# A change to a kernel

A Trainium2 kernel in raw Bass. Each change is traced through the code before it is run; then its result is given, and at the end why.

## The inputs

From the reference program:

~~~python
D_MODEL = 1024
BATCH = 1
SEQ = 256
DEPTH = 2
N_MIXERS = 2
HEAD_DIM = 64
N_HEADS = D_MODEL // HEAD_DIM
N_RWKV = (DEPTH + 1) // 2
N_MOBA = DEPTH // 2
DECAY_LORA = max(32, int(round(1.8 * D_MODEL ** 0.5 / 32)) * 32)
AAA_LORA = max(32, int(round(1.8 * D_MODEL ** 0.5 / 32)) * 32)
GATE_LORA = max(32, int(round(0.6 * D_MODEL ** 0.8 / 32)) * 32)
GN_EPS = HEAD_DIM * 1e-5
MOBA_BLOCK = 256
MOBA_TOPK = 3
Q_CHUNK = 128
ROPE_THETA = 10000.0
D_FF = -(-8 * D_MODEL // (3 * 256)) * 256
ALPHA = (2 * DEPTH) ** 0.25
BETA = (8 * DEPTH) ** -0.25
LN_EPS = 1e-5
DEPTH_2 = 4
N_MIXERS_2 = 3
N_A_LAYERS = (DEPTH_2 + 2) // 3
N_B_LAYERS = (DEPTH_2 + 1) // 3
N_C_LAYERS = DEPTH_2 // 3
RMS_EPS = 1e-6
CONV_W = 3
NA_HEAD_DIM = 64
NA_HEADS = D_MODEL // NA_HEAD_DIM
GRID_W = 64
NA_MAX_ROWS = 8
NA_COLS = 16
NA_QCOLS = 16
NA_SPAN = NA_QCOLS + NA_COLS
HYENA_ORDER = 2
HYENA_BANDS = 16
HYENA_EMB = 1 + 2 * HYENA_BANDS
HYENA_FILTER_HIDDEN = 64
HYENA_DECAY_TARGET = 1e-2
def setup_inputs(seed=0):
    out = dict(first_inputs(seed))
    for name, value in second_inputs(seed + 1).items():
        if name != "x":
            out[name + "_2"] = value
    return out
def setup_inputs(seed=0):
    import zlib
    import numpy as np
    out = dict(_drawn_inputs(seed))
    spreads = {}
    factors = {'rwkv_w1': 3.936,
     'rwkv_w2': 3.85,
     'rwkv_a0': 2.766,
     'rwkv_k_k': 3.86,
     'rwkv_gn_b': 5.739,
     'b_q_norm_g_2': 8.0,
     'b_k_norm_g_2': 8.0,
     'b_rpb_2': 36.557,
     'c_short_b_2': 6.875,
     'c_f_b1_2': 8.0,
     'c_f_b2_2': 8.0,
     'c_f_freq_2': 8.0}
    for name, (base, spread) in spreads.items():
        noise = np.random.default_rng([zlib.crc32(name.encode()), seed]).standard_normal(out[name].shape)
        drawn = base * np.exp(spread * noise) if base else spread * noise
        out[name] = __import__('jax').numpy.asarray(drawn.astype(out[name].dtype))
    for name, factor in factors.items():
        out[name] = (out[name] * factor).astype(out[name].dtype)
    return out
~~~

## The kernel

This version passes the check below. Parts that the changes do not touch are left out, as marked.

~~~python
from contextlib import ExitStack, contextmanager
import numpy as np
import concourse.bass as bass
from concourse import mybir
F32 = mybir.dt.float32
F32R = mybir.dt.float32r
BF16 = mybir.dt.bfloat16
U32 = mybir.dt.uint32
ALU = mybir.AluOpType
ACT = mybir.ActivationFunctionType
AX_X = mybir.AxisListType.X
P = 128
SEQ, D = 256, 1024
TT, KT = SEQ // P, D // P
HEADS, HD = 16, 64
# ... lines 16 to 26 left out
CH = 64
STEPS = (2, 4, 8, 16, 32)
UNITS = 2 * TT
# ... lines 30 to 42 left out
LAYERS = ("rwkv", "ffn", "moba", "ffn", "conv", "ffn", "near", "ffn", "hyena", "ffn", "conv", "ffn")
# ... lines 44 to 56 left out
        before = dict(self.count)
# ... lines 58 to 65 left out
def program(nc, A, out, layers=LAYERS):
# ... lines 67 to 72 left out
    def scope(*tensors):
        with ExitStack() as s:
            return [s.enter_context(nc.sbuf_tensor(n, shape, (dtype or [F32])[0])) for n, shape, *dtype in tensors]
# ... lines 76 to 79 left out
    [ART] = scope(("ar_turned", [P, 2, KT, SEQ]))
    [RHS] = scope(("rhs_rw", [P, TT, 2, KT, HD]))
    ah, al = keep("operand_hi", [P, KT, SEQ], F32R), keep("operand_lo", [P, KT, SEQ], F32R)
    tok = keep("token_scratch", [P, TT, D])
# ... lines 84 to 90 stand in the diff
    stat = keep("stat", [P, 64])
    mom = keep("moments", [P, TT, 2])
    rstd = keep("rstd", [P, 32])
    acc = ctx.enter_context(nc.psum_tensor("acc", [P, 4, 512], F32))
    aux = ctx.enter_context(nc.psum_tensor("aux", [P, 4, 512], F32))
    with ExitStack() as s:
        def rwkv(name, shape, dtype=F32):
            return s.enter_context(nc.sbuf_tensor(name, shape, dtype))
        [TM] = scope(("t_rw", [P, TT, 2, KT, CH]))
        [YF] = scope(("y_rw", [P, TT, D]))
        R, K, V = rwkv("r_rw", [P, TT, D]), rwkv("k_rw", [P, TT, D]), rwkv("v_rw", [P, TT, D])
        IC = rwkv("iclr_rw", [P, TT, D])
        KK = rwkv("kk_rw", [P, TT, D])
        DEC, TMP = scope(("decay_rw", [P, TT, D]), ("tmp_rw", [P, TT, D]))
        AKRK = rwkv("akrk_rw", [P, TT, 2, KT, 2, CH])
        VEC, L1, L2, LW, LA, MU = scope(
# ... lines 107 to 114 stand in the diff
        BTT = rwkv("b_turned", [P, KT, SEQ])
        [FM] = scope(("transition_rw", [P, 2, KT, HD]))
        KTT = rwkv("k_turned", [P, KT, SEQ])
        G2 = rwkv("g2_rw", [P, D])
        G2b = rwkv("g2b_rw", [GLORA - P, D])
        SG, SGb = rwkv("sg_rw", [P, SEQ]), rwkv("sgb_rw", [GLORA - P, SEQ])
        DCOL = rwkv("decay_col", [P, KT, 3])
        KEEP = rwkv("keep_masks", [P, 2, CH])
        I64 = rwkv("ident_64", [P, CH])
# ... lines 124 to 130 stand in the diff
    MIX = [TMP[:].rearrange("p t (k n) -> p (t k) n", n=SEQ), KK[:].rearrange("p t (k n) -> p (t k) n", n=SEQ)]
    HH, HL, SILU, HM, FIRSTG = scope(
        ("hidden_hi", [P, FK, SEQ], F32R), ("hidden_lo", [P, FK, SEQ], F32R),
        ("silu_ff", [P, 2, TT, 256]), ("hidden_ff", [P, 2, TT, 256]), ("first_rms_gain", [P, D]))
    with ExitStack() as s:
# ... lines 136 to 145 left out
        [BIAS] = scope(("bias_at", [P, HEADS, BIAS_W]))
        [BIASL] = scope(("bias_lo", [P, HEADS, BIAS_W], F32R))
    OH, OL, CT, ZT, CV, YT = scope(
        ("conv_hi", [P, KT, SEQ], F32R), ("conv_lo", [P, KT, SEQ], F32R), ("c_conv", [P, KT, SEQ]),
        ("z_conv", [P, KT, SEQ]), ("conv_out", [P, KT, SEQ]), ("y_conv", [P, KT, SEQ]))
    HV, HX1, HX2, HF, EO2, FR, WIN, SKIP, STAGE, DFT, DFTP, DTMP, IDFT, EMBT, FW, FW3, TAPS3, FCOL, H1, ARG, ONES, COL, SGN, NCOL = scope(
# ... lines 152 to 161 left out
    HCV = tok[:].rearrange("p b (k n) -> p b k n", n=SEQ)
# ... lines 163 to 165 left out
    w_used = [sem(f"w_used{s}") for s in range(SLOTS)]
    m = {n: sem(n) for n in (
        "x_in", "x2_in", "rwkv_in", "vec_in", "gn_in", "consts_in", "res_in", "ln_in", "moba_in", "causal_in", "near_in", "bias_in", "bias_masked", "bias_hi_ready", "ident_r_set", "hyena_in", "rev2_in", "fw3_built",
        "halves_set", "presets", "ones_set", "identb_set", "causal_set", "bias_ready",
# ... lines 170 to 178 stand in the diff
        "silu_ready", "hidden_ready", "hidden_turned", "hidden_hi", "hidden_lo", "hidden_last",
        "in_done", "qk_square", "qk_summed", "qk_done", "qk_turned", "qk_copied", "scores_ready", "max_ready", "probs_ready", "probs_normed",
        "probs_turned", "probs_copied_a", "probs_copied_v", "o_ready",
        "c_done", "z_done", "y_done", "conv_hi_done", "conv_lo_done",
# ... lines 183 to 194 left out
    def ps(b):
        return acc[:, b, :] if b < 4 else aux[:, b - 4, :]
    def heads_of(b):
        return ps(b).rearrange("p (k n) -> p k n", k=KT)
    def half_of(s):
        return slice(s * CH, (s + 1) * CH)
    def chunk(t, s):
        return slice(t * P + s * CH, t * P + (s + 1) * CH)
    def head(e, kt):
        return slice((2 * kt + e) * HD, (2 * kt + e + 1) * HD)
    def nth(q, at=None):
        n = q // SLOTS + 1
        return n if at is None else at[0] * (at[1] // SLOTS) + n
# ... lines 208 to 235 left out
    def _(pe):
        due = Tally(pe)
# ... lines 238 to 246 left out
        def block_tokens(q, pair, at=None, operand_half=None, after={}):
            for i in range(4):
                if operand_half and i % 2 == 0:
                    operand_half()
                pe.wait_ge(w_lo[(q + i) % SLOTS], nth(q + i, at))
# ... lines 252 to 256 left out
        def keep_busy(n, bank=7):
            for _ in range(n):
                pe.matmul(ps(bank), ident[:], ident[:].unsqueeze(1).to_broadcast([P, 4, P]), start=True, stop=True)
        def first_block(q, src, turn_after, after):
            keep_busy({"moba": 5, "near": 3}.get(after, 0))
            turn(src, 0)
            keep_busy({"rwkv": 3, "ffn": 0 if src is tok else 3, "moba": 3, "near": 1}.get(after, 0))
# ... lines 264 to 274 left out
        def block_channels(q, pair, operand_waits=False, after={}):
            for i in range(4):
# ... lines 277 to 280 left out
                for kk in range(2):
                    kt = 2 * i + kk
                    for c in range(4):
                        for x, w in PE_PASSES:
                            mm = pe.matmul(acc[:, 2 * pair + c // 2, (c % 2) * SEQ:(c % 2 + 1) * SEQ],
                                           W[w][:, s, kk * 512 + c * P:kk * 512 + (c + 1) * P], (ah, al)[x][:, kt, :],
                                           start=(kt == 0 and c % 2 == 0 and (x, w) == (0, 0)),
                                           stop=(kt == KT - 1 and c % 2 == 1 and (x, w) == (1, 0)), skip_group_check=True)
# ... lines 289 to 291 left out
        def project(q, tiles, hi, lo, before, first=0):
# ... lines 293 to 322 left out
        def rwkv(q):
# ... lines 324 to 385 left out
            for t in range(TT):
                for n, src in enumerate((IC, R, K, KK)):
# ... lines 388 to 393 left out
                        pe.wait_ge(m["rkv_done"], due(m["rkv_done"]))
                    for kt in range(KT):
                        mm = pe.transpose(ps(2 * n + kt // 4)[:, (kt % 4) * P:(kt % 4 + 1) * P], src[:, t, kt * P:(kt + 1) * P], ident[:])
                    mm.then_inc(m["rows_turned"], 1)
# ... lines 398 to 407 stand in the diff
                for kt in range(4 * x, 4 * x + 4):
                    for e, s in ((0, 0), (1, 1), (0, 1), (1, 0)):
                        of, at = half_of(e), chunk(t, s)
                        mm = pe.matmul(ps(b + e)[half_of(s), (kt % 4) * P:(kt % 4 + 1) * P], src[of, kt, at], ART[of, :, kt, at],
                                       start=True, stop=True, skip_group_check=True)
                mm.then_inc(m["rb_ready"] if src is BTT else m["akrk_ready"], 1)
            freed()
            by_own_rows(0, 0)
            freed()
            by_both_rows(2, 0, 0, BTT)
# ... lines 418 to 432 stand in the diff
                for kt in range(KT):
                    for s in range(2):
                        mm = pe.matmul(ps(b)[half_of(s), kt * CH:(kt + 1) * CH], left(half_of(s), t, e, kt), right(half_of(s), t, e, kt),
                                       start=(start and kt == 0), stop=(stop and kt == KT - 1), skip_group_check=True)
                return mm
            matrix = lambda x: lambda of, t, e, kt: x[of, t, e, kt, :]
            tokens = lambda x: lambda of, t, e, kt: x[of, t, head(e, kt)]
# ... lines 440 to 454 stand in the diff
                        mm = pe.matmul(ps(b)[half_of(s), cols], INV[half_of(1 - s), t, e, kt, :], TM[half_of(1 - s), t, e, kt, :],
                                       start=(kt == 0), stop=(kt == KT - 1), skip_group_check=True)
                    if not final:
                        for s in range(2):
                            mm = pe.matmul(ps(b + 1)[half_of(1 - s), cols], TM[half_of(1 - s), t, e, kt, :], INV[half_of(1 - s), t, e, kt, :],
                                           start=(kt == 0), stop=(kt == KT - 1), skip_group_check=True)
                mm.then_inc(m["e_ready"], 1)
# ... lines 462 to 468 stand in the diff
                pe.matmul(ps(6 * t + c), SGb[:, t * P:(t + 1) * P], G2b[:, cs], start=False, stop=True).then_inc(m["gate_ready"], 1)
            def keys_by_values(t):
                if t == 0:
                    pe.wait_ge(m["akrk_copied"], due(m["akrk_copied"]))
                    pe.wait_ge(m["v_centred"], due(m["v_centred"]))
# ... lines 474 to 506 stand in the diff
                                 start=(start and kt == 0), stop=(stop and kt == KT - 1), skip_group_check=True)
            def two_chunks(c, b, left, right, start=True, stop=True):
                for kt in range(KT):
# ... lines 510 to 514 left out
            def by_values(t, b):
                for left, right, first in ((by_key(1), tokens(V), True), (matrix(RBT), matrix(U0), False)):
                    for e in range(2):
                        mm = by_chunks(2 * t + e, b + e, left, right, start=first, stop=False)
                return mm
            def next_state(c):
                for kt in range(KT):
                    for e in range(2):
                        of = half_of(e)
                        mm = pe.matmul(ps(states[c])[of, kt * HD:(kt + 1) * HD], FM[of, c - 1, kt, :], ST[of, c - 1, kt, :], start=False,
                                       stop=(kt == KT - 1), skip_group_check=True)
                mm.then_inc(m["fs_ready"], 1)
            def by_state(c):
                t, s = c // 2, c % 2
                for kt in range(KT):
                    for e in range(2):
                        of = half_of(e)
                        mm = pe.matmul(ps((4, 2)[t] + e)[half_of(s), kt * HD:(kt + 1) * HD], ART[of, 1, kt, chunk(t, s)], ST[of, c - 1, kt, :],
# ... lines 533 to 543 stand in the diff
            by_values(0, 4).then_inc(m["y_started"], 1)
            pe.wait_ge(m["s_ready"], due(m["s_ready"]))
            pe.wait_ge(m["f_copied"], due(m["f_copied"], 2))
            next_state(1)
# ... lines 548 to 551 left out
            for left, right, first in ((tokens(K), tokens(V), True), (tokens(IC), matrix(U0), False)):
# ... lines 553 to 556 left out
            for kt in range(KT):
                for e in range(2):
                    mm = to_channels(3, 7, matrix(WM), matrix(RBT), e, kt, True, True)
# ... lines 560 to 583 left out
        def taps(f, a, c, b):
# ... lines 585 to 588 left out
            for x in range(2):
                of = half_of(x)
                mm = pe.matmul(aux[:, b + x, :], H1[of, a * P:(a + 1) * P], FW3[of, f, cols_of(c)], start=True, stop=True)
# ... lines 592 to 595 left out
        def ffn(q, normed, after, following):
# ... lines 597 to 604 left out
            first_block(q, tok if normed else X, 1 if normed else 3, after)
            with due.loop((FB - 1) // 2, {m["hidden_ready"]: 2 * TT, m["hidden_lo"]: 2}) as i:
                for b in range(2):
                    block_tokens(q + 4 + 4 * b, 1 - b, at=(i, 8))
# ... lines 609 to 614 left out
        def attention(q, near):
# ... lines 616 to 622 left out
            def scores(p):
                for t in range(TT):
                    keys = SEQ if near else (t + 1) * P
                    for h in range(2):
                        of = slice(h * HD, (h + 1) * HD)
                        mm = pe.matmul(aux[:, h, t * SEQ:t * SEQ + keys], QT[of, p, t * P:(t + 1) * P], KTT2[of, p, 0:keys],
                                       start=True, stop=False, skip_group_check=True)
                    for h in range(2):
                        if near:
                            cs = slice((TT - TT * t) * GRID_W, (TT - TT * t) * GRID_W + SEQ)
                            pe.matmul(aux[:, h, t * SEQ:(t + 1) * SEQ], IDR[:], BIASH[:, 2 * p + h, cs], start=False, stop=False,
                                      skip_group_check=True)
                            mm = pe.matmul(aux[:, h, t * SEQ:(t + 1) * SEQ], IDR[:], BIASL[:, 2 * p + h, cs], start=False, stop=True,
                                           skip_group_check=True)
                        else:
                            mm = pe.matmul(aux[:, h, t * SEQ + t * P:t * SEQ + (t + 1) * P], identb[:, 0:P], CAUSAL[:],
                                           start=False, stop=True, skip_group_check=True)
# ... lines 640 to 648 left out
            def values(p):
                pe.wait_ge(m["probs_copied_a"], due(m["probs_copied_a"]))
                pe.wait_ge(m["probs_copied_v"], due(m["probs_copied_v"]))
                for k in range(TT):
                    seen_by = slice(0 if near else k * P, SEQ)
                    for h in range(2):
                        of = slice(h * HD, (h + 1) * HD)
                        mm = pe.matmul(aux[of, 2, seen_by], VTOK[:, k, (2 * p + h) * HD:(2 * p + h + 1) * HD], PT[:, h, k, seen_by],
                                       start=(k == 0), stop=(k == TT - 1), skip_group_check=True)
# ... lines 658 to 671 left out
            for j in range(6):
# ... lines 673 to 679 left out
                else:
                    first_block(q, tok if near else X, 1 if near else 3, "ffn")
# ... lines 682 to 738 left out
        def hyena(q):
            def turn_dft():
                for k in range(4):
                    for t in range(TT):
                        at = k * SEQ + t * P
# ... lines 744 to 846 left out
            turn(tok, 0)
            keep_busy(5)
            turn(tok, 1)
# ... lines 850 to 871 left out
            for t in range(TT):
                turn(tok, t)
            project(q + IN_Q, KT, ah, al, operand_steps())
        for n, kind in enumerate(layers):
            {"rwkv": rwkv, "ffn": lambda q: ffn(q, n > LAYER_NORMS, layers[n - 1], (layers[n + 1:] or (None,))[0]), "moba": lambda q: attention(q, False), "near": lambda q: attention(q, True),
             "conv": lambda q: conv(q, n == LAYER_NORMS), "hyena": hyena}[kind](start[n])
    @block.scalar
    def _(act):
        due = Tally(act)
        def split(q, at=None):
            s = q % SLOTS
            act.wait_ge(w_full[s], 16 * nth(q) if at is None else at[0] * (16 * at[1] // SLOTS) + 16 * nth(q))
            if q >= SLOTS:
                act.wait_ge(w_used[s], nth(q - SLOTS, at))
            act.activation(whi[:, s, :], raw[:, s, :], ACT.Copy).then_inc(w_hi[s], 1)
        def ahead(q, n, at=None):
            for k in range(n):
                if q + k + SLOTS < quarters:
                    split(q + k + SLOTS, at)
        def operand(t):
            for h in range(2):
                act.wait_ge(m["turned"], due(m["turned"]))
                act.activation(ah[:, 4 * h:4 * h + 4, t * P:(t + 1) * P], aux[:, 2 * t + h, :].rearrange("p (k n) -> p k n", n=P), ACT.Copy)\
# ... lines 895 to 898 left out
        def residual(n, q):
            more = n < len(layers) - 1
            rms = more and n >= LAYER_NORMS - 1
            def square(t):
# ... lines 903 to 906 left out
                act.activation(tok[:, t, :], X[:, t, :], ACT.Square, accum_out=stat[:, 56 + t:57 + t]).then_inc(m["square_ready"], 1)
# ... lines 908 to 926 left out
        def rwkv(q):
            def copy_out(dst, c, q):
                act.wait_ge(w_used[q % SLOTS], nth(q))
                for t in range(TT):
                    last = act.activation(dst[:, t, c * 512:(c + 1) * 512], acc[:, 2 * c + t, :], ACT.Copy)
                last.then_inc(m["rkv_done"], 1)
            def mix_hi(src, h):
                act.wait_ge(m["mix_f_ready"], due(m["mix_f_ready"]))
                ks = slice(4 * h, 4 * h + 4)
                act.activation(ah[:, ks, :], MIX[src][:, ks, :], ACT.Copy).then_inc(m["hi_ready"], 1)
# ... lines 937 to 956 left out
            act.activation(LA[0:LORA, :], aux[0:LORA, 1, 0:SEQ], ACT.Copy).then_inc(m["lora_mid"], 1)
# ... lines 958 to 974 left out
            copy_out(V, 0, q + 19)
# ... lines 976 to 984 left out
            copy_out(V, 1, q + 23)
            for t in range(TT):
                for n, dst in enumerate((BTT, ART[:, 1], KTT, ART[:, 0])):
                    act.wait_ge(m["rows_turned"], due(m["rows_turned"]))
                    for h in range(2 - t):
# ... lines 990 to 1020 stand in the diff
                act.wait_ge(m["y_ready"], due(m["y_ready"]))
                act.activation(KK[:, t, :].rearrange("p (e n) -> p e n", e=2), (aux[:, 0:2, :], acc[:, 2:4, :])[t], ACT.Square).then_inc(m["y_squared"], 1)
            both_operands()
            ahead(q + IN_Q, OUT_Q - 4)
# ... lines 1025 to 1030 left out
        def ffn(q, following):
            def silu(q, odd, pair, at=None):
                act.wait_ge(w_used[(q + 3) % SLOTS], nth(q + 3, at))
# ... lines 1034 to 1036 left out
            def hidden_hi(dst, odd):
                act.wait_ge(m["hidden_turned"], due(m["hidden_turned"]))
                act.activation(dst, aux[:, odd, :].rearrange("p (k n) -> p k n", k=2), ACT.Copy).then_inc(m["hidden_hi"], 1)
# ... lines 1040 to 1053 left out
            for k in range(FK - 4):
                ahead(q + FB * 4 + k, 1)
                if k < PAIRS:
                    act.wait_ge(m["bias_masked"], due(m["bias_masked"]))
                    act.activation(BIASH[:, 2 * k:2 * k + 2, :], BIAS[:, 2 * k:2 * k + 2, :], ACT.Copy).then_inc(m["bias_hi_ready"], 1)
        def attention(q, near):
            grid = lambda x: x.rearrange("p (g n) -> p g n", n=GRID_W)
            def copy_turned(dst, backwards):
                for b in range(4):
                    act.wait_ge(m["qk_turned"], due(m["qk_turned"]))
                    for kk in range(2):
                        src = aux[:, b, kk * SEQ:(kk + 1) * SEQ]
                        if backwards:
                            last = act.activation(grid(dst[:, 2 * b + kk, :]), grid(src)[:, :, ::-1], ACT.Copy)
                    if not backwards:
                        last = act.activation(dst[:, 2 * b:2 * b + 2, :], aux[:, b, :], ACT.Copy)
                    last.then_inc(m["qk_copied"], 1)
            if near:
                act.activation(IDR[:], ident[:], ACT.Copy).then_inc(m["ident_r_set"], 1)
            for j in range(5):
                ahead(q + 4 * j, 4)
                if near and j < 4:
                    act.wait_ge(w_used[(q + 4 * j + 3) % SLOTS], nth(q + 4 * j + 3))
                    dst = (QTOK, KTOK)[j // 2]
                    act.activation(dst[:, :, (j % 2) * 512:(j % 2 + 1) * 512], acc[:, 2 * (j % 2):2 * (j % 2) + 2, :], ACT.Copy)
# ... lines 1079 to 1094 left out
            def copy_probs():
                act.wait_ge(m["probs_turned"], due(m["probs_turned"]))
                due(m["probs_turned"])
                if near:
                    act.activation(PT[:, 0], aux[:, 2, :].rearrange("p (k n) -> p k n", k=TT), ACT.Copy).then_inc(m["probs_copied_a"], 1)
                else:
                    act.activation(PT[:, 0, 0, :], aux[:, 2, 0:SEQ], ACT.Copy)
                    act.activation(PT[:, 0, 1, P:SEQ], aux[:, 2, SEQ + P:2 * SEQ], ACT.Copy).then_inc(m["probs_copied_a"], 1)
            def output_hi(p):
                act.wait_ge(m["o_ready"], due(m["o_ready"]))
                src = grid(aux[:, 2, 0:SEQ])
                act.activation(grid(ah[:, p, :]), src[:, :, ::-1] if near else src, ACT.Copy).then_inc(m["hi_ready"], 1)
# ... lines 1107 to 1121 left out
        def conv(q):
            for j in range(6):
                ahead(q + 4 * j, 4)
                if j < 2:
                    act.wait_ge(w_used[(q + 4 * j + 3) % SLOTS], nth(q + 4 * j + 3))
                    act.activation(CT[:, 4 * j:4 * j + 4, :].rearrange("p (b k) n -> p b (k n)", b=2), acc[:, 2 * j:2 * j + 2, :], ACT.Copy)\
                       .then_inc(m["c_done"], 1)
                if j >= 4:
                    act.wait_ge(m["y_done"], due(m["y_done"]))
                    act.activation(OH[:, 4 * (j - 4):4 * (j - 3), :], YT[:, 4 * (j - 4):4 * (j - 3), :], ACT.Copy).then_inc(m["conv_hi_done"], 1)
            ahead(q + IN_Q, OUT_Q - 4)
        def hyena(q):
            def copy_idft():
                act.wait_ge(m["idft_turned"], due(m["idft_turned"]))
                act.activation(IDFT[:].rearrange("p k n -> p (k n)").rearrange("p (b n) -> p b n", b=2), aux[:, 2:4, :], ACT.Copy, scale=1.0 / SEQ)\
# ... lines 1137 to 1146 left out
            def copy_cv(j):
                act.wait_ge(m["cv_turned"], due(m["cv_turned"]))
                dst, c = (HV, HX1, HX2)[j // 2], j % 2
                act.activation(dst[:, :, cols_of(c)], aux[:, 2:4, :], ACT.Copy).then_inc(m["cv_copied"], 1)
            def copy_even(b):
                act.wait_ge(m["freq_ready"], due(m["freq_ready"]))
                due(m["freq_ready"])
                act.activation(EVEN, aux[:, b, :], ACT.Copy).then_inc(m["even_copied"], 1)
# ... lines 1155 to 1168 left out
            inside.update({at: lambda: copy_even(0) for at in ((0, 1), (0, 3), (1, 1), (1, 3), (5, 1), (5, 3))})
# ... lines 1170 to 1180 left out
        for n, kind in enumerate(layers):
            {"rwkv": rwkv, "ffn": lambda q: ffn(q, (layers[n + 1:] or (None,))[0]), "moba": lambda q: attention(q, False),
# ... lines 1183 to 1185 left out
    def _(dve):
        due = Tally(dve)
        def split(q, at=None):
            s = q % SLOTS
            dve.wait_ge(w_hi[s], nth(q, at))
            dve.tensor_tensor(wlo[:, s, :], raw[:, s, :], whi[:, s, :].bitcast(F32), ALU.subtract).then_inc(w_lo[s], 1)
        def ahead(q, n, at=None):
            for k in range(n):
                if q + k + SLOTS < quarters:
                    split(q + k + SLOTS, at)
        def used(q, at=None):
            dve.wait_ge(w_used[q % SLOTS], nth(q, at))
# ... lines 1198 to 1213 left out
        def residual(n, q):
# ... lines 1215 to 1243 left out
            def rms_normed(t):
                dve.wait_ge(m["rstd_ready"], due(m["rstd_ready"]))
                dve.scalar_tensor_tensor(out=tok[:, t, :], in0=X[:, t, :], scalar=rstd[:, t:t + 1], in1=gain[:], op0=ALU.mult, op1=ALU.mult)\
# ... lines 1247 to 1300 left out
        def rwkv(q):
# ... lines 1302 to 1351 left out
            step(dve.tensor_tensor(KK[:], K[:], vec(0), ALU.mult))
            step(dve.tensor_tensor(DEC[:], KK[:], KK[:], ALU.mult))
# ... lines 1354 to 1358 left out
            step(dve.scalar_tensor_tensor(out=tok[:], in0=IC[:], scalar=-1.0, in1=vec(1), op0=ALU.add, op1=ALU.mult))
            dve.scalar_tensor_tensor(out=K[:], in0=tok[:], scalar=1.0, in1=K[:], op0=ALU.add, op1=ALU.mult).then_inc(m["k_and_bonus"], 1)
            dve.wait_ge(m["k_and_bonus"], due(m["k_and_bonus"]))
            dve.wait_ge(m["rstd_ready"], due(m["rstd_ready"]))
            step(dve.tensor_tensor(by_head(KK[:]), by_head(KK[:]), wide(rstd[:], [P, TT * HEADS, HD], 2), ALU.mult))
            step(dve.tensor_tensor(IC[:], KK[:], IC[:], ALU.mult))
            def scaled(t):
# ... lines 1366 to 1372 left out
                dve.scalar_tensor_tensor(out=KK[:, t, :], in0=KK[:, t, :], scalar=-1.0, in1=before, op0=ALU.mult, op1=ALU.mult)\
# ... lines 1374 to 1377 left out
            step(dve.tensor_tensor(tok[:], R[:], vec(2), ALU.mult))
            step(dve.tensor_tensor(tok[:], tok[:], K[:], ALU.mult))
            dve.tensor_reduce(BONUS[:].rearrange("p t h -> p (t h)"), by_head(tok[:]), AX_X, ALU.add).then_inc(m["k_and_bonus"], 1)
            due(m["rows_turned"], 4)
            for n, dst in enumerate((BTT, ART[:, 1], KTT, ART[:, 0])):
                dve.wait_ge(m["rows_turned"], due(m["rows_turned"]))
                dve.tensor_copy(dst[:, 4:8, P:SEQ], ps(2 * n + 1).rearrange("p (k n) -> p k n", n=P)).then_inc(m["rows_copied_v"], 1)
            many = lambda v, n: wide(v, [P, n, CH], 1)
            def set_turned(t, x, b):
                dve.wait_ge(m["rb_ready"], due(m["rb_ready"]))
                ks = slice(4 * x, 4 * x + 4)
                for e in range(2):
                    two = ps(b + e).rearrange("p (k x n) -> p k x n", k=4, x=2)
                    dve.copy_predicated(INVT[:, t, e, ks, :], many(PICK[:, 3, :], 4), two[:, :, 0, :])
# ... lines 1392 to 1402 stand in the diff
                                             KEEP[:].unsqueeze(1).to_broadcast([P, 4, 2, CH]), ALU.mult)
                last.then_inc(m["akrk_copied"], 1)
            def masked_product(g):
                n, u = g // UNITS, g % UNITS
# ... lines 1407 to 1421 stand in the diff
            dve.wait_ge(m["rkv_done"], due(m["rkv_done"], 2))
            of_heads = lambda x: x.rearrange("p (h d) -> p h d", d=HD)
            spread = lambda v: wide(v, [P, HEADS, HD], 2)
            def bonus(t):
                step(dve.tensor_tensor(of_heads(BG[:, t, :]), of_heads(V[:, t, :]), spread(BONUS[:, t, :]), ALU.mult))
            def biased(t):
                if t == 0:
                    dve.wait_ge(m["gn_in"], due(m["gn_in"], 32))
                step(dve.tensor_tensor(BG[:, t, :], BG[:, t, :], GN[:, 1, :], ALU.add))
            def means(t):
                hs = slice(t * HEADS, (t + 1) * HEADS)
                step(dve.tensor_reduce(stat[:, hs], of_heads(V[:, t, :]), AX_X, ALU.add))
                step(dve.tensor_scalar(stat[:, hs], stat[:, hs], 1.0 / HD, None, ALU.mult))
            def centred(t):
                last = dve.tensor_tensor(of_heads(V[:, t, :]), of_heads(V[:, t, :]), spread(stat[:, t * HEADS:(t + 1) * HEADS]), ALU.subtract)
# ... lines 1437 to 1440 left out
            between.update({11 + k: lambda k=k: ahead(q + 20 + k, 1) for k in range(4)})
            for g in range(2, UNITS * len(STEPS)):
                masked_product(g)
                if g in between:
# ... lines 1445 to 1451 stand in the diff
                dve.wait_ge(done, due(done))
                dve.tensor_tensor(ST[:, c - 1], heads_of(states[c - 1]), wide(DCOL[:, :, c - 1], [P, KT, HD], 2), ALU.mult).then_inc(m["s_ready"], 1)
            def transition(c, b):
                dve.tensor_tensor(FM[:, c - 1], heads_of(b), many(I64[:], KT), ALU.add).then_inc(m["f_copied"], 1)
            def by_scores(c, b):
                at = chunk(c // 2, c % 2)
                dve.tensor_tensor(ART[:, 1, :, at], heads_of(b), ART[:, 1, :, at], ALU.add).then_inc(m["z_copied"], 1)
            def variance(t):
                dve.wait_ge(m["y_squared"], due(m["y_squared"]))
                sums = stat[:, t * HEADS:(t + 1) * HEADS]
                step(dve.tensor_reduce(sums, of_heads(KK[:, t, :]), AX_X, ALU.add))
                dve.tensor_scalar(sums, sums, 1.0 / HD, GN_EPS, ALU.mult, ALU.add).then_inc(m["ms_ready"], 1)
                due(m["ms_ready"])
            def scaled_out(t):
# ... lines 1466 to 1469 left out
                step(dve.tensor_tensor(YF[:, t, :], YF[:, t, :], GN[:, 0, :], ALU.mult))
            def with_bonus(t):
                step(dve.tensor_tensor(YF[:, t, :], YF[:, t, :], BG[:, t, :], ALU.add))
            def gated(t):
                for c in range(2):
                    cs = slice(c * 512, (c + 1) * 512)
                    dve.wait_ge(m["gate_ready"], due(m["gate_ready"]))
                    last = dve.tensor_tensor(YF[:, t, cs], ps(6 * t + c), YF[:, t, cs], ALU.mult)
# ... lines 1478 to 1675 left out
        def hyena_tables(k):
            cosine, minus_sine = STAGE[:, :, 0, 1:2].rearrange("p n o -> p (n o)"), STAGE[:, :, 1, 1:2].rearrange("p n o -> p (n o)")
            side, angle, inverse, root, other, by_cos, by_sin, swapped = [COL[:, n, :] for n in range(8)]
# ... lines 1679 to 1711 left out
        def hyena(q):
# ... lines 1713 to 1754 left out
            def gated(n, c):
                cs = cols_of(c)
                for t in range(TT):
                    dve.wait_ge(m["idft_ready"], due(m["idft_ready"]))
                    dst, by = (tok, HX2) if n else (HV, HX1)
# ... lines 1760 to 1829 left out
        for n, kind in enumerate(layers):
# ... lines 1831 to 1833 left out
            else:
                {"rwkv": rwkv, "ffn": lambda q: ffn(q, (layers[n + 1:] or (None,))[0]), "moba": lambda q: attention(q, False),
# ... lines 1836 to 1838 left out
    def _(pool):
        due = Tally(pool)
# ... lines 1841 to 1849 left out
        def load_ln(n):
            load(lng[:], A["ln_g"][n].partition_broadcast(P), m["ln_in"])
            load(lnb[:], A["ln_b"][n].partition_broadcast(P), m["ln_in"])
# ... lines 1853 to 1855 left out
        pool.memset(CUM[:], 0.0).then_inc(m["cum_zeroed"], 1)
        pool.memset(SPAN[:], 0.0).then_inc(m["cum_zeroed"], 1)
# ... lines 1858 to 1864 left out
        pool.wait_ge(m["cum_zeroed"], due(m["cum_zeroed"], 2))
        middle = slice(CH // 2, CH // 2 + CH)
        for s in range(2):
            of = half_of(s)
            load(CUM[of, :, of], A["cum"][middle, :, middle], m["vec_in"])
            load(PICK[of, :, :], A["pick"][of, :, of], m["vec_in"])
            load(LOWT[of, :, :], A["level_masks"][of, 0:len(STEPS), of], m["vec_in"])
            pool.dma_start(I64[of, :], A["ident"][of, of]).then_inc(m["masks_in"], 16)
        for s, t, c, part in ((0, 0, 0, 0), (1, 0, 0, 1), (1, 0, 1, 0), (0, 1, 1, 1), (0, 1, 2, 0), (1, 1, 2, 1)):
            pool.dma_start(SPAN[half_of(s), t, c:c + 1], A["span"][middle, part:part + 1], allow_slow_non_contiguous=True)                .then_inc(m["vec_in"], 16)
# ... lines 1875 to 1879 left out
            pool.wait_ge(m["hidden_lo"], due(m["hidden_lo"]))
        def rwkv():
            pool.wait_ge(m["vec_in"], due(m["vec_in"], 16 * 18))
            pool.wait_ge(m["masks_in"], due(m["masks_in"], 32))
# ... lines 1884 to 1895 stand in the diff
            pool.wait_ge(m["rows_turned"], due(m["rows_turned"], 8))
# ... lines 1897 to 1910 stand in the diff
                pool.tensor_tensor(rstd[:, hs], stat[:, hs], half[:, hs], ALU.pow).then_inc(m["rstd_ready"], 1)
        def before(n):
            pool.wait_ge(m["residual_done"], TT * n)
        def load_moba():
# ... lines 1915 to 1930 left out
        def load_hyena(q):
# ... lines 1932 to 1939 left out
            for t in range(TT):
                of = half_of(t)
                for a in range(2):
                    load_next(STAGE[of, TT + a], A["dft"][a::2, t, 0:5:4, :])
                    load_next(WIN[of, a, :], A["window"][a::2, t, :])
            pool.dma_start(SGN[:], A["dft"][:, 0, 2, 0:1], allow_slow_non_contiguous=True).then_inc(m["hyena_in"], 16)
            for x in range(2):
                of = half_of(x)
                load_next(FW3[of], A["f_w3"][:, :, 0:D].rearrange("o p n -> p o n"))
                load_next(REV3[0][of], A["f_w3"][0, :, D:2 * D])
                load_next(FCOL[of, :], A["f_cols"])
                load_next(FW[0:EMB, 0, of], A["f_w1"])
                load_next(FW[:, 1, of], A["f_w2"])
# ... lines 1953 to 1958 left out
            for x in range(2):
                load(REV3[1][half_of(x)], A["f_w3"][1, :, D:2 * D], m["rev2_in"])
# ... lines 1961 to 1968 left out
        def norms(n):
# ... lines 1970 to 1978 left out
            operands = sum({"rwkv": 8, "hyena": 8, "moba": 4 + PAIRS, "near": 4 + PAIRS}.get(kind, 4) for kind in layers[:n + 1])
            if n + 1 < len(layers):
                pool.wait_ge(m["operand_ready"], operands)
                if n + 1 < LAYER_NORMS:
                    load_ln(n + 1)
# ... lines 1984 to 1986 left out
        inside = {"rwkv": rwkv, "near": near, "hyena": hyena}
# ... lines 1988 to 2104 left out
~~~

## The check

Each version is built for the chip and then run in the instruction-level simulator with its race detector on. The run must end, and the outputs must be finite and agree with the reference within bounds. A version can fail by a data race, a semaphore race, a deadlock, NaN or inf, wrong values, a read of memory that it has not written, or a refusal by the build. The simulator fills memory that was never written with NaN and refuses most reads of bytes that still belong to an earlier tile.

## Change 1, to the kernel above

~~~diff
--- before.py
+++ after.py
@@ -84,7 +84,7 @@
     ident = keep("ident_sb", [P, P])
     identb = keep("identb_sb", [P, P], BF16)
     taps = keep("taps_sb", [P, 2, 3, KT])
-    [NM0] = scope(("n_first", [P, 2, KT, P]))
+    [INVS] = scope(("n_swapped", [P, TT, 2, KT, CH]))
     lng = keep("ln_gain", [P, D])
     lnb = keep("ln_bias", [P, D])
     half = keep("minus_half", [P, 32])
@@ -107,8 +107,7 @@
             ("vec_rw", [P, 3, D]), ("l1_rw", [P, KT, 2 * LORA + GLORA]), ("l2_rw", [LORA + 1, 2, D]),
             ("lora_w", [LORA + 1, SEQ]), ("lora_a", [LORA + 1, SEQ]), ("mu_sb", [P, 6, KT]))
         WM, U0, ST = scope(("w_rw", [P, TT, 2, KT, HD]), ("u_rw", [P, TT, 2, KT, HD]), ("state_rw", [P, 3, KT, HD]))
-        [NM1] = scope(("n_second", [P, 2, KT, P]))
-        SPARE, INV, INVT = rwkv("n_room", [P, 2, KT, P]), rwkv("inv_rw", [P, TT, 2, KT, CH]), rwkv("invt_rw", [P, TT, 2, KT, CH])
+        NM, INV, INVT = rwkv("n_rw", [P, TT, 2, KT, CH]), rwkv("inv_rw", [P, TT, 2, KT, CH]), rwkv("invt_rw", [P, TT, 2, KT, CH])
         RBT = rwkv("rb_rw", [P, TT, 2, KT, CH])
         CUM, SPAN = scope(("cum_rw", [P, 2, P]), ("span_rw", [P, TT, 3]))
         [BG] = scope(("bonus_gate", [P, TT, D]))
@@ -124,7 +123,7 @@
         PICK = rwkv("pick_masks", [P, 4, CH], U32)
         LOWT = rwkv("low_turned", [P, len(STEPS), CH])
         BONUS = rwkv("bonus_rw", [P, TT, HEADS])
-    GN, NM = tok, (NM0, NM1)
+    GN = tok
     K_FLAT = KTT[:].rearrange("p k n -> p (k n)")
     DECAYS = [(K_FLAT[:, 0:D], K_FLAT[:, D:2 * D], tok[:, 0, :]), (VEC[:, 1, :], VEC[:, 0, :], tok[:, 1, :])]
     XT, XX = IC[:].rearrange("p t (k n) -> p (t k) n", n=SEQ), DEC[:].rearrange("p t (k n) -> p (t k) n", n=SEQ)
@@ -170,9 +169,9 @@
         "gain_in", "half_done", "residual_done", "ln_done", "square_ready", "eps_added", "ms_ready", "rstd_ready", "token_ready", "turned", "hi_ready", "operand_ready", "dve_step",
         "mix_f_ready", "mix_ready", "rkv_done", "lora1_ready", "lora_mid", "lora2_ready", "lora_out", "cum_ready", "span_ready",
         "exp_ready", "k_and_bonus", "scaled_ready",
-        "cum_zeroed", "masks_in", "masks_built", "t_reset", "n_zeroed",
+        "cum_zeroed", "masks_in", "masks_built", "t_reset",
         "rows_turned", "rows_copied_a", "rows_copied_v",
-        "n_ready", "rb_ready", "rb_copied", "akrk_ready", "akrk_copied", "inv_set",
+        "n_ready", "n_swapped0", "n_swapped1", "rb_ready", "rb_copied", "akrk_ready", "akrk_copied", "inv_set",
         "t_ready", "t_copied", "e_ready", "e_copied",
         "gate_ready", "v_centred", "av_ready", "rhs_copied", "w_ready", "w_copied", "u_ready", "u_copied",
         "f_ready", "f_copied", "z_ready", "z_copied", "g_ready", "s_ready", "fs_ready", "y_started", "y_ready", "y_squared",
@@ -398,10 +397,10 @@
             def freed():
                 pe.wait_ge(m["rows_copied_a"], due(m["rows_copied_a"]))
                 pe.wait_ge(m["rows_copied_v"], due(m["rows_copied_v"]))
-            def by_own_rows(b, t, swapped=0):
+            def by_own_rows(b, t):
                 for kt, e, s in each():
                     of, at = half_of(e), chunk(t, s)
-                    mm = pe.matmul(ps(b + e)[half_of(s ^ swapped), kt * CH:(kt + 1) * CH], ART[of, 0, kt, at], BTT[of, kt, at], start=True, stop=True,
+                    mm = pe.matmul(ps(b + e)[half_of(s), kt * CH:(kt + 1) * CH], ART[of, 0, kt, at], BTT[of, kt, at], start=True, stop=True,
                                    skip_group_check=True)
                 mm.then_inc(m["n_ready"], 1)
             def by_both_rows(b, t, x, src):
@@ -418,15 +417,12 @@
             freed()
             by_both_rows(4, 0, 1, BTT)
             freed()
-            by_own_rows(6, 0, swapped=1)
+            by_own_rows(6, 1)
             pe.wait_ge(m["e_copied"], 2)
-            by_own_rows(0, 1)
+            by_both_rows(0, 1, 0, BTT)
             pe.wait_ge(m["rb_copied"], due(m["rb_copied"]))
-            by_both_rows(2, 1, 0, BTT)
+            by_both_rows(2, 1, 1, BTT)
             pe.wait_ge(m["rb_copied"], due(m["rb_copied"]))
-            by_both_rows(4, 1, 1, BTT)
-            pe.wait_ge(m["inv_set"], due(m["inv_set"], 2))
-            by_own_rows(6, 1, swapped=1)
             last = len(STEPS) - 1
             def by_chunks(u, b, left, right, start=True, stop=True):
                 t, e = u // 2, u % 2
@@ -440,15 +436,18 @@
             by_key = lambda n: lambda of, t, e, kt: AKRK[of, t, e, kt, n, :]
             def product(u):
                 for kt in range(KT):
-                    mm = pe.matmul(ps(u % 2)[:, kt * CH:(kt + 1) * CH], NM[u // 2][:, u % 2, kt, :], INVT[:, u // 2, u % 2, kt, :],
-                                   start=(kt == 0), stop=(kt == KT - 1))
+                    for s in range(2):
+                        of = half_of(s)
+                        mm = pe.matmul(ps(4 + u % 2)[half_of(1 - s), kt * CH:(kt + 1) * CH], NM[of, u // 2, u % 2, kt, :], INVT[of, u // 2, u % 2, kt, :],
+                                       start=(kt == 0), stop=(kt == KT - 1), skip_group_check=True)
                 mm.then_inc(m["t_ready"], 1)
             def step_ready(copies):
                 pe.wait_ge(m["t_copied"], due(m["t_copied"]))
                 pe.wait_ge(m["e_copied"], due(m["e_copied"], copies))
+                pe.nop(nofuse=True)
             def extension(u, final=False):
                 t, e = u // 2, u % 2
-                b = 2 + u if final else 2 + 2 * (u % 2)
+                b = (6, 7, 0, 1)[u] if final else (6, 0)[u % 2]
                 for kt in range(KT):
                     cols = slice(kt * CH, (kt + 1) * CH)
                     for s in range(2):
@@ -462,7 +461,7 @@
             def keys(k):
                 if k:
                     pe.wait_ge(m["akrk_copied"], due(m["akrk_copied"]))
-                by_both_rows(6, k // 2, k % 2, KTT)
+                by_both_rows(2, k // 2, k % 2, KTT)
             def gate(t, c):
                 cs = slice(c * 512, (c + 1) * 512)
                 pe.matmul(ps(6 * t + c), SG[:, t * P:(t + 1) * P], G2[:, cs], start=True, stop=False)
@@ -474,33 +473,33 @@
                 else:
                     pe.wait_ge(m["rhs_copied"], due(m["rhs_copied"]))
                 for e in range(2):
-                    mm = by_chunks(2 * t + e, 6 + e, by_key(0), tokens(V))
+                    mm = by_chunks(2 * t + e, 2 + e, by_key(0), tokens(V))
                 mm.then_inc(m["av_ready"], 1)
             pe.wait_ge(m["e_copied"], 2 * TT)
             product(0)
             product(1)
             pe.wait_ge(m["rb_copied"], due(m["rb_copied"], 2))
-            pe.wait_ge(m["inv_set"], due(m["inv_set"], 2))
+            pe.wait_ge(m["inv_set"], due(m["inv_set"], UNITS))
             with due.loop(last, {m["t_copied"]: UNITS, m["e_copied"]: 2 * UNITS}):
                 for u in range(UNITS):
                     step_ready(2)
+                    extension(u)
                     product((u + 2) % UNITS)
-                    extension(u)
             for u in range(UNITS):
                 step_ready(2 if u < 2 else 1)
+                extension(u, final=True)
                 if u < 2:
                     product(u + 2)
-                extension(u, final=True)
                 keys(u)
             for u in range(UNITS):
                 if u >= 2:
                     pe.wait_ge(m["e_copied"], due(m["e_copied"]))
-                by_chunks(u, u, matrix(INVT), tokens(KK)).then_inc(m["w_ready"], 1)
+                by_chunks(u, 4 + u, matrix(INVT), tokens(KK)).then_inc(m["w_ready"], 1)
             for t in range(TT):
                 keys_by_values(t)
             pe.wait_ge(m["rhs_copied"], due(m["rhs_copied"]))
             for u in range(UNITS):
-                by_chunks(u, 4 + u, matrix(INVT), matrix(RHS)).then_inc(m["u_ready"], 1)
+                by_chunks(u, u, matrix(INVT), matrix(RHS)).then_inc(m["u_ready"], 1)
             def to_channels(c, b, left, right, e, kt, start, stop):
                 t, of = c // 2, half_of(c % 2)
                 return pe.matmul(ps(b)[half_of(e), kt * HD:(kt + 1) * HD], left(of, t, e, kt), right(of, t, e, kt),
@@ -533,11 +532,10 @@
                                        start=False, stop=(kt == KT - 1), skip_group_check=True)
                 if s:
                     mm.then_inc(m["y_ready"], 1)
-            pe.wait_ge(m["w_copied"], due(m["w_copied"], 2))
+            pe.wait_ge(m["u_copied"], due(m["u_copied"], 2))
             two_chunks((0, 1), states, tokens(K), tokens(V), stop=False)
-            pe.wait_ge(m["u_copied"], due(m["u_copied"], 2))
             two_chunks((0, 1), states, tokens(IC), matrix(U0), start=False).then_inc(m["g_ready"], 1)
-            pe.wait_ge(m["w_copied"], due(m["w_copied"], 2))
+            pe.wait_ge(m["w_copied"], due(m["w_copied"], UNITS))
             pe.wait_ge(m["u_copied"], due(m["u_copied"], 2))
             two_chunks((1, 2), (2, 6), matrix(WM), tokens(IC)).then_inc(m["f_ready"], 1)
             two_chunks((1, 2), (3, 7), matrix(WM), matrix(RBT)).then_inc(m["z_ready"], 1)
@@ -990,31 +988,27 @@
                         last = act.activation(dst[:, 4 * h:4 * h + 4, t * P:(t + 1) * P], ps(2 * n + h).rearrange("p (k n) -> p k n", n=P), ACT.Copy)
                     last.then_inc(m["rows_copied_a"], 1)
             for t in range(TT):
-                act.wait_ge(m["n_ready"], due(m["n_ready"], 1 + t))
-                if t == 0:
-                    act.wait_ge(m["n_zeroed"], due(m["n_zeroed"], TT))
+                act.wait_ge(m["n_ready"], due(m["n_ready"]))
                 for e in range(2):
-                    for s in range(2):
-                        last = act.activation(NM[t][half_of(s), e, :, half_of(1 - s)], heads_of(e)[half_of(s)], ACT.Copy)
-                    last.then_inc(m["e_copied"], 1)
+                    act.activation(NM[:, t, e], heads_of(6 * t + e), ACT.Copy).then_inc(m["e_copied"], 1)
             def rhs(t):
                 act.wait_ge(m["av_ready"], due(m["av_ready"]))
                 for e in range(2):
-                    last = act.activation(RHS[:, t, e], heads_of(6 + e), ACT.Copy)
+                    last = act.activation(RHS[:, t, e], heads_of(2 + e), ACT.Copy)
                 last.then_inc(m["rhs_copied"], 1)
             ahead(q + 20, 4)
             last = len(STEPS) - 1
             for g in range(UNITS * len(STEPS)):
                 n, u = g // UNITS, g % UNITS
                 t, e = u // 2, u % 2
-                b = 2 + u if n == last else 2 + 2 * (g % 2)
+                b = (6, 7, 0, 1)[u] if n == last else (6, 0)[g % 2]
                 act.wait_ge(m["e_ready"], due(m["e_ready"]))
                 act.activation(INVT[:, t, e], heads_of(b), ACT.Copy).then_inc(m["e_copied"], 1)
                 if n < last:
                     act.activation(INV[:, t, e], heads_of(b + 1), ACT.Copy).then_inc(m["e_copied"], 1)
             for u in range(UNITS):
                 act.wait_ge(m["w_ready"], due(m["w_ready"]))
-                act.activation(WM[:, u // 2, u % 2], heads_of(u), ACT.Copy).then_inc(m["w_copied"], 1)
+                act.activation(WM[:, u // 2, u % 2], heads_of(4 + u), ACT.Copy).then_inc(m["w_copied"], 1)
             for t in range(TT):
                 rhs(t)
             for t in range(TT):
@@ -1392,11 +1386,11 @@
                     last = dve.tensor_tensor(RBT[:, t, e, ks, :], two[:, :, 1, :], many(KEEP[:, 1, :], 4), ALU.mult)
                 last.then_inc(m["rb_copied"], 1)
             def set_inverse(t):
-                dve.wait_ge(m["n_ready"], due(m["n_ready"], 2))
+                dve.wait_ge(m[f"n_swapped{t}"], 32)
                 for e in range(2):
-                    dve.copy_predicated(INV[:, t, e], many(PICK[:, 2, :], KT), heads_of(6 + e)).then_inc(m["inv_set"], 1)
+                    dve.copy_predicated(INV[:, t, e], many(PICK[:, 2, :], KT), INVS[:, t, e]).then_inc(m["inv_set"], 1)
             def set_keys(k):
-                t, x, b = k // 2, k % 2, 6
+                t, x, b = k // 2, k % 2, 2
                 dve.wait_ge(m["akrk_ready"], due(m["akrk_ready"]))
                 for e in range(2):
                     last = dve.tensor_tensor(AKRK[:, t, e, 4 * x:4 * x + 4], ps(b + e).rearrange("p (k x n) -> p k x n", k=4, x=2),
@@ -1407,15 +1401,15 @@
                 if g == 0 or g >= UNITS:
                     dve.wait_ge(m["t_reset"], due(m["t_reset"], 1 if g else TT))
                 dve.wait_ge(m["t_ready"], due(m["t_ready"]))
-                dve.copy_predicated(TM[:, u // 2, u % 2], many(LOWT[:, n, :].bitcast(U32), KT), heads_of(g % 2)).then_inc(m["t_copied"], 1)
+                dve.copy_predicated(TM[:, u // 2, u % 2], many(LOWT[:, n, :].bitcast(U32), KT), heads_of(4 + g % 2)).then_inc(m["t_copied"], 1)
             dve.wait_ge(m["masks_built"], due(m["masks_built"], 2))
             dve.wait_ge(m["presets"], due(m["presets"], 4))
             set_turned(0, 0, 2)
             set_turned(0, 1, 4)
+            set_turned(1, 0, 0)
             set_inverse(0)
-            set_turned(1, 0, 2)
             masked_product(0)
-            set_turned(1, 1, 4)
+            set_turned(1, 1, 2)
             masked_product(1)
             set_inverse(1)
             dve.wait_ge(m["k_and_bonus"], due(m["k_and_bonus"]))
@@ -1445,7 +1439,7 @@
                     between[g]()
             for u in range(UNITS):
                 dve.wait_ge(m["u_ready"], due(m["u_ready"]))
-                dve.tensor_copy(U0[:, u // 2, u % 2], heads_of(4 + u)).then_inc(m["u_copied"], 1)
+                dve.tensor_copy(U0[:, u // 2, u % 2], heads_of(u)).then_inc(m["u_copied"], 1)
             states = (0, 1, 6)
             def state(c):
                 done = m["g_ready"] if c == 1 else m["fs_ready"]
@@ -1884,12 +1878,10 @@
             pool.tensor_copy(KEEP[:], PICK[:, 0:2, :]).then_inc(m["masks_built"], 1)
             pool.tensor_tensor(LOWT[:], LOWT[:], I64[:].unsqueeze(1).to_broadcast([P, len(STEPS), CH]), ALU.subtract).then_inc(m["masks_built"], 1)
             rsqrt(32)
-            pool.memset(NM0[:], 0.0).then_inc(m["n_zeroed"], 1)
             pool.wait_ge(m["scaled_ready"], due(m["scaled_ready"], 8))
             for x in (INVT, INV):
                 if x is INV:
                     pool.wait_ge(m["k_and_bonus"], due(m["k_and_bonus"], 2))
-                    pool.memset(NM1[:], 0.0).then_inc(m["n_zeroed"], 1)
                 for t in range(TT):
                     pool.tensor_copy(x[:, t].rearrange("p e k n -> p (e k) n"), I64[:].unsqueeze(1).to_broadcast([P, HEADS, CH]))\
                         .then_inc(m["presets"], 1)
@@ -1897,14 +1889,18 @@
             for t in range(TT):
                 pool.tensor_copy(TM[:, t].rearrange("p e k n -> p (e k) n"), I64[:].unsqueeze(1).to_broadcast([P, HEADS, CH]))\
                     .then_inc(m["t_reset"], 1)
+            for t in range(TT):
+                pool.wait_ge(m["e_copied"], due(m["e_copied"], 2))
+                for s in range(2):
+                    pool.dma_start(INVS[half_of(1 - s), t], NM[half_of(s), t]).then_inc(m[f"n_swapped{t}"], 16)
+            pool.wait_ge(m["inv_set"], due(m["inv_set"], UNITS))
+            load_ln(0)
             for k, name in enumerate(("gn_g", "gn_b")):
                 load(GN[:, k, :], A[name].partition_broadcast(P), m["gn_in"])
             for g in range(UNITS * (len(STEPS) - 1)):
                 u = g % UNITS
                 pool.wait_ge(m["e_ready"], due(m["e_ready"]))
                 pool.tensor_copy(TM[:, u // 2, u % 2], I64[:].unsqueeze(1).to_broadcast([P, KT, CH])).then_inc(m["t_reset"], 1)
-            pool.wait_ge(m["t_ready"], due(m["t_ready"], UNITS * len(STEPS)))
-            load_ln(0)
             for t in range(TT):
                 hs = slice(t * HEADS, (t + 1) * HEADS)
                 pool.wait_ge(m["ms_ready"], due(m["ms_ready"]))
~~~

### Trace

1. Hunks in order.
 - `NM0` (scope) becomes `INVS`, 2·2·8·64·4 = 8192 bytes per partition.
 - `NM1` plus `SPARE` becomes one compact `NM`, 8192 bytes.
 - `GN, NM = tok, (...)` shrinks to `GN = tok`.
 - Semaphore `n_zeroed` goes; `n_swapped0/1` are added.
 - PE setup: `by_own_rows(6, 1)`, then `by_both_rows` into banks 0 and 2.
 - `product` uses 64-row halves and banks 4/5; `extension` uses pairs (6,7)/(0,1), final banks 6,7,0,1; a `nop` is added.
 - Keys and key-values move to 2/3, W to 4–7, U to 0–3.
 - PE state waits, ACT copies, DVE banks and order, and the Pool code follow suit.

2. Aliasing. `scope` leaves its `ExitStack` before returning, so its bytes are reused by what follows. `INVS` is followed by `lng` and `lnb`, 4096 bytes each: exactly its 8192. `load_ln(0)` now runs much earlier. Can it overwrite `INVS` while that is being read? Pool first runs `pool.wait_ge(m["inv_set"], due(m["inv_set"], UNITS))`, which is 4, and each increment sits on a `copy_predicated` that reads `INVS`. All four reads are finished by then, and that line closes it.

3. `NM` stands where `SPARE` stood, at the base shared with `VEC` and `WM`; `INV` and `INVT` keep their offsets 8K and 16K. t=0 of `NM` covers `VEC[:,0]` and t=1 covers `VEC[:,1]`. The removed `n_zeroed` wait carried `k_and_bonus`. Can ACT write `NM` while DVE still reads `VEC`? ACT waits `n_ready` 1, from `by_own_rows(0, 0)`, which follows `freed()` with its wait on `rows_copied_v`. DVE writes that increment after `scaled` and after the `BONUS` reduce, and its queue is strict FIFO. `VEC` is dead by then. `VEC[:,2]` lies at 8K under `INV`, whose preset still waits `k_and_bonus`.

4. `WM` over `NM`: ACT writes `WM` after `w_ready`, behind every product on PE, and matmuls complete in program order. The swap DMAs also read `NM`; they reach PE through `n_swapped`, then `inv_set` 4, which is waited before the loop. So the DMA reads come before the `WM` writes.

5. Values. Before, `NM[t][half s, e, :, half(1-s)]` with zeros elsewhere put half s's product at output half 1-s. The new matmul takes `NM[of]`, `INVT[of]` into `half_of(1 - s)`: the same sum without the zero rows. Start at kt=0 clears the bank over the two quadrants of each half separately; kt=1..7 write other columns, whose bits are clear, and overwrite. The Trainium skill gives zero regions per bank and quadrant, so the halves do not disturb each other.

6. Does `INVS` equal the old swapped PSUM result? `INVS[half_of(1 - s), t]` comes from `NM[half_of(s), t]`, a plain fp32 copy of N for half s. The former matmul with `swapped=1` wrote the same N to the other half. Both DMAs cover all 128 partitions, 16 each, and DVE waits for the full 32 on a separate semaphore per t. The new `copy_predicated` inputs all start at partition 0, so operand legality holds.

7. Setup banks. The transposes held 2n and 2n+1. The fourth `freed()` covers n=3, so `by_own_rows(6, 1)` has banks 6/7 free, and all of `BTT` and `ART[:,0]` for t=1. `by_both_rows(0,1,0)` follows `e_copied` 2 (banks 0/1 read by ACT). `by_both_rows(2,1,1)` follows `rb_copied` 1, which is `set_turned(0,0,2)`. The next wait, 2, covers `set_turned(0,1,4)` before products enter 4/5 and also finishes `INVT` for t=0. DVE's order 2,4,0,2 matches PE's.

8. Is there a cycle? DVE stops at `set_inverse(0)` for the DMA, which needs only `e_copied` 2 and Pool's earlier presets. `masked_product(0)` needs product(0), which PE issues before its `inv_set` wait. `set_turned(1,1)` and `masked_product(1)` follow, then `n_swapped1` after `e_copied` 4. `t_reset` 2 is issued before Pool waits on anything new. PE then gets `rb_copied` 4 and `inv_set` 4. No cycle.

9. Loop counts. Step g waits `t_copied` g+1 and `e_copied` 2(g+1). With four increments from `NM`, this means extensions 0..g-2 are copied.
 - g=0: 6/7 are free by `e_copied` 4.
 - g=1: 0/1 are free by `rb_copied` 4.
 - g=2: value 6, extension 0 copied; the pair 6/7 may be reused, and product(0) of the next level sees the new `INVT[0]`.
 - g=15: value 32, extension 13 copied, pair 0/1 free.
 Product g+2 reuses bank 4+g%2 after masked product g. Extension before product does no harm here: they use different banks, the product reads `INVT` of unit (u + 2) % 4 and not of the unit u that ACT rewrites after the extension, and both stand after the same waits. The `nop` sits after them and increments nothing.

10. Final level. u=0 waits 34 (extension 14 done), bank 6; u=1 waits 36, bank 7; u=2 waits 37, bank 0; u=3 waits 38, bank 1. Keys use 2/3, released by `rb_copied` 4 and then by `akrk_copied`.
 W: bank 4 after `t_copied` 19 and bank 5 after 20; banks 6/7 after 37/38; `INVT[2]`, `INVT[3]` after 39, 40. The total of increments is 4+32+4 = 40, so the waits are met.

11. Key-values take 2/3 after the fourth `akrk_copied`. U takes 0/1, copied by 39/40, and 2/3 after `rhs_copied` 2. States write 0/1 after `u_copied` 2, which also supplies `U0` for t=0. `w_copied` 4 and `u_copied` 4 release 2, 3, 6, 7 and also 4/5 for `by_values(0, 4)`. Readers match: ACT `heads_of(4 + u)`, DVE `heads_of(u)`.

12. Other removals. Pool's `t_ready` 20 guarded only the old `NM0` bytes under `lng` and `lnb`. `t_reset` still follows `e_ready`, after the extension has read `TM`. The remaining `set_keys` and `gate` calls are in left-out lines; the printed banks agree on both sides.

13. Weighing: no fault was found. The riskiest new access is the swapped DMA into `INVS` under `lng`/`lnb`, closed by Pool's `inv_set` wait before `load_ln(0)`; next is ACT's write of `NM` over `VEC`, closed by `rows_copied_v` in `freed()`. The version is expected to pass.

Verdict before the run: it passes the check (chance of passing: 87 in 100).

### Result

The version passed the check.

## Why change 1 passed

A near version failed with a semaphore race:

~~~text
SemaphoreRace: DVE (I-11119) waits for semaphore $173 n_swapped >= 32, which can be met by Pool (I-13455) (incremented it to 16), Pool (I-13456) (incremented it to 32) and also by Pool (I-13458) (incremented it to 48), Pool (I-13459) (incremented it to 64): on hardware the wait may pass after either.
~~~

From that version to this one:

~~~diff
--- before.py
+++ after.py
@@ -172,5 +172,5 @@
         "cum_zeroed", "masks_in", "masks_built", "t_reset",
         "rows_turned", "rows_copied_a", "rows_copied_v",
-        "n_ready", "n_swapped", "rb_ready", "rb_copied", "akrk_ready", "akrk_copied", "inv_set",
+        "n_ready", "n_swapped0", "n_swapped1", "rb_ready", "rb_copied", "akrk_ready", "akrk_copied", "inv_set",
         "t_ready", "t_copied", "e_ready", "e_copied",
         "gate_ready", "v_centred", "av_ready", "rhs_copied", "w_ready", "w_copied", "u_ready", "u_copied",
@@ -1387,5 +1387,5 @@
                 last.then_inc(m["rb_copied"], 1)
             def set_inverse(t):
-                dve.wait_ge(m["n_swapped"], due(m["n_swapped"], 32))
+                dve.wait_ge(m[f"n_swapped{t}"], 32)
                 for e in range(2):
                     dve.copy_predicated(INV[:, t, e], many(PICK[:, 2, :], KT), INVS[:, t, e]).then_inc(m["inv_set"], 1)
@@ -1893,5 +1893,5 @@
                 pool.wait_ge(m["e_copied"], due(m["e_copied"], 2))
                 for s in range(2):
-                    pool.dma_start(INVS[half_of(1 - s), t], NM[half_of(s), t]).then_inc(m["n_swapped"], 16)
+                    pool.dma_start(INVS[half_of(1 - s), t], NM[half_of(s), t]).then_inc(m[f"n_swapped{t}"], 16)
             pool.wait_ge(m["inv_set"], due(m["inv_set"], UNITS))
             load_ln(0)
~~~

The easiest break is DVE reading `INVS` before both half copies of its t have landed. `set_inverse` waits `dve.wait_ge(m[f"n_swapped{t}"], 32)`, and the two Pool DMAs of that t increment only that semaphore, 16 each. So 32 means both have arrived.

In the near version all four DMAs increment one `n_swapped`, and DVE waits for 32 and then 64. Pool's only wait between the pairs is `pool.wait_ge(m["e_copied"], due(m["e_copied"], 2))`. Its second value, 4, comes from ACT after `n_ready` 2 and does not depend on DVE having passed 32. The t=1 DMAs can therefore be in flight while DVE waits. The message names this: I-11119's wait can be met by I-13455 and I-13456, and also by I-13458 and I-13459.

The rule is in the message and on the DMA page: a DMA counts up to 16 in parts, the writes of different DMAs are not ordered among themselves, and two in flight on one semaphore can let a wait pass early, seen as stale reads on trn2.

The early `load_ln(0)`, over the bytes of `INVS`, is held back by Pool's wait for `inv_set` 4.

The trace in hindsight. The forecast was right. Step 6 decided it: "DVE waits for the full 32 on a separate semaphore per t" is the very difference from the near version, though the step does not ask what a shared semaphore would do. Step 2 closes the reuse under `lng` and `lnb` with `inv_set` 4. The counts hold on recounting: `e_copied` 4+32+4 = 40, `t_ready` 4·5 = 20, and 32 at g=15 means extensions 0..13 are copied. Step 3 rests partly on the left-out body of `scaled`, and step 12 says its `set_keys` and `gate` calls are left out; the pass in the simulator settles both doubts there only.

To carry over. When a matmul result is replaced by several DMAs that a consumer awaits in stages, check that each stage's wait counts only its own DMAs, or that the later DMAs cannot start before the earlier wait has passed or the earlier DMAs have completed.
